# A change to a kernel

A Trainium2 kernel in raw Bass. Each change is traced through the code before it is run; then its result is given, and at the end why.

## The inputs

From the reference program:

~~~python
D_MODEL = 1024
BATCH = 1
SEQ = 512
DEPTH = 1
DEC_BATCH = 8
DEC_SEQ = 1
PAST_LEN = 256
PAGE_SIZE = 128
HEAD_DIM = 64
H_FOX = 8
H_NSA = 8
H_KV = 2
GQA_GROUP = H_NSA // H_KV
W_FOX = H_FOX * HEAD_DIM
W_NSA = H_NSA * HEAD_DIM
W_KV = H_KV * HEAD_DIM
D_FF = 2816
CMP_STRIDE = 16
CMP_LEN = 32
CMP_RATIO = CMP_LEN // CMP_STRIDE
CMP_HIDDEN = HEAD_DIM
SLC_LEN = 64
SLC_TOPN = 16
WINDOW = 512
ROPE_THETA = 10000.0
Q_BLOCK = 128
EPS = 1e-6
NEG = -1e30
FORCE_SCORE = 1e4
N_PAGES = PAST_LEN // PAGE_SIZE
N_POOL = (5 * DEC_BATCH * N_PAGES + 3) // 4
WIN_BUF = min(WINDOW, PAST_LEN)
IN_SPLITS = (W_FOX, W_FOX, W_FOX, H_FOX, W_NSA, 6 * W_KV, 3 * H_NSA)
IN_COLS = W_FOX * 3 + H_FOX + W_NSA + 6 * W_KV + 3 * H_NSA
kernel_name = 'hymba_fox_nsa_macaron_decode_step'
~~~

The reference program's inputs, by name, type and shape:

~~~text
x_prompt: float32 [1, 512, 1024]
x_sample: float32 [8, 1, 1024]
cache_fox_kv: float32 [1, 20, 128, 2, 8, 64]
cache_fox_logf: float32 [1, 20, 128, 8]
cache_nsa_kv: float32 [1, 20, 128, 4, 2, 64]
state_nsa_win_kv: float32 [1, 8, 256, 2, 2, 64]
page_table: int32 [8, 2]
g_ffn1_pre: float32 [1, 1024]
w_ffn1_gate: float32 [1, 1024, 2816]
w_ffn1_up: float32 [1, 1024, 2816]
w_ffn1_down: float32 [1, 2816, 1024]
g_ffn1_post: float32 [1, 1024]
g_mix_pre: float32 [1, 1024]
w_in: float32 [1, 1024, 2848]
b_fox_f: float32 [1, 8]
w_cmpk_1: float32 [1, 2048, 64]
w_cmpk_2: float32 [1, 64, 64]
pe_cmpk: float32 [1, 32, 64]
w_cmpv_1: float32 [1, 2048, 64]
w_cmpv_2: float32 [1, 64, 64]
pe_cmpv: float32 [1, 32, 64]
g_fox_out: float32 [1, 512]
g_nsa_out: float32 [1, 512]
w_out: float32 [1, 1024, 1024]
g_mix_post: float32 [1, 1024]
g_ffn2_pre: float32 [1, 1024]
w_ffn2_gate: float32 [1, 1024, 2816]
w_ffn2_up: float32 [1, 1024, 2816]
w_ffn2_down: float32 [1, 2816, 1024]
g_ffn2_post: float32 [1, 1024]
~~~

## The kernel

This version passes the check below. Parts that the changes do not touch are left out, as marked.

~~~python
from contextlib import ExitStack
import numpy as np
import concourse.bass as bass
from concourse import mybir
F32 = mybir.dt.float32
F32R = mybir.dt.float32r
BF16 = mybir.dt.bfloat16
I32 = mybir.dt.int32
ALU = mybir.AluOpType
ACT = mybir.ActivationFunctionType
AX = mybir.AxisListType
P = 128
D_MODEL, SEQ, DEC, PAST, PAGE = 1024, 512, 8, 256, 128
TOK = SEQ + DEC
HALF = TOK // 2
DH, HF, HN, HKV = 64, 8, 8, 2
D_FF = 2816
CMP_STRIDE, CMP_LEN = 16, 32
THETA, EPS, NEG = 10000.0, 1e-6, -1e30
KT = D_MODEL // P
FT = D_FF // P
QT = SEQ // P
SCALE = DH ** -0.5
GROUPS = (12, 10)
# ... lines 25 to 33 left out
ROWS = DEC * HF
WARM = (34, 28, 20)
HSQ_PE, HSS_AT = 4, 2
# ... lines 37 to 46 left out
N_SEG = X_PAGES * PAGE // CMP_STRIDE
# ... lines 48 to 52 left out
TILES = (["fg"] + ["fq"] * 4 + ["fk"] * 4 + ["fv"] * 4
         + ["nq"] * 4 + ["cmpk", "slck", "wink", "cmpv", "slcv", "winv"])
NPROJ = len(TILES)
ROPED = ("nq", "cmpk", "slck", "wink")
AUXED = ROPED + ("fg", "fv", "slcv", "winv")
STACKED = ("fq", "nq", "fk", "slck", "wink")
STORED = {5 + n: ("fox", n) for n in range(8)}
# ... lines 60 to 63 left out
GAINS = ["ffn1_pre", "ffn1_post", "mix_pre", "out", "mix_post", "ffn2_pre", "ffn2_post"]
FFN_ITEMS = 2 * FT + 2 * 2 * KT
IT_PROJ = FFN_ITEMS
IT_OUT = IT_PROJ + NPROJ
IT_F2 = IT_OUT + KT
N_ITEMS = IT_F2 + FFN_ITEMS
FFN_STEPS = FFN_ITEMS // 2
def const_columns():
    at, out = 0, {}
# ... lines 73 to 87 left out
        part = []
        for kind, g, size, _, gates in ffn_phases():
# ... lines 90 to 110 left out
    def __init__(self, phase, par, m=None, i=None):
        self.kind, self.g, self.size, before, gates = phase
        self.number, self.i, self.par = m, i, par
        self.m = m if i is None else i * 2 + (2 + par)
        self.M = self.m + before
        self.gate = self.m + gates
        self.offset = before + 2 + par
def run_ffn(eng, body):
    for phase in ffn_phases():
# ... lines 120 to 122 left out
        with eng.Fori(0, (size - 4) // 2) as i:
            for par in (0, 1):
                body(Step(phase, par, i=i))
        for m in (size - 2, size - 1):
            body(Step(phase, m % 2, m=m))
def layer_kernel(nc, I, O):
    with ExitStack() as ctx:
        made = {}
        def sem(name):
# ... lines 132 to 146 stand in the diff
        class Region:
            def __init__(self, start, size):
                self.at, self.end = start, start + size
            def put(self, name, shape, dt):
                here = self.at
                size = int(np.prod(shape[1:])) * (2 if dt == BF16 else 4)
                self.at += -(-size // 32) * 32
                assert self.at <= self.end, (name, self.at, self.end)
                return nc.alloc_sbuf_tensor_at(name, shape, dt, offset=here)
        cc, ncol = const_columns()
        kept = cc["causal"][0]
        tile_b = TOK * 4
        fixed = Region(base, 16384)
        C = fixed.put("consts", [P, kept], F32)
        gains = fixed.put("gains", [P, KT * len(GAINS) + 1], F32)
        R1 = fixed.put("token_rstd", [P, TOK], F32)
# ... lines 163 to 177 left out
        H = dense.put("H", [P, KT, TOK], F32)
        xh0 = dense.at
        XH = dense.put("XH", [P, KT, TOK], F32R)
        xl0 = dense.at
        XL = dense.put("XL", [P, KT, TOK], F32R)
        w_at = dense.at
        RAW = dense.put("RAW", [P, 2, 2, KT * P], F32)
        WH = dense.put("WH", [P, 2, KT * P], F32R)
        WL = dense.put("WL", [P, 2, KT * P], F32R)
        a0, asize = dense.end, base + room - dense.end
        ffn = Region(a0, asize)
        UH = ffn.put("UH", [P, GROUPS[0], TOK], F32R)
        UL = ffn.put("UL", [P, GROUPS[0], TOK], F32R)
        Y = ffn.put("Y", [P, KT, TOK], F32)
        GT = ffn.put("GT", [P, 2, TOK], F32)
        UT = ffn.put("UT", [P, 2, TOK], F32)
        ST = ffn.put("ST", [P, 2, TOK], F32)
# ... lines 195 to 200 stand in the diff
        KXN = att.put("KXN", [P, 4, SEQ], F32)
        VTN = att.put("VTN", [P, QT, 2 * P], F32)
        f0 = att.at
# ... lines 204 to 206 left out
        att.at = f0 + 24640
        p0 = att.at
        PTS = att.put("PTS", [P, PT_SLOTS, QT, P], F32)
        t0 = att.at
        TR = att.put("TR", [P, 4, TOK], F32)
        r0 = att.at
        PR = [att.put("PRB", [P, 4, SEQ], F32)]
        att.at = r0 + 4 * tile_b
        pa0 = att.at
# ... lines 216 to 229 left out
        rope = Region(r0, 4 * tile_b)
        RO = rope.put("RO", [P, 2, TOK], F32)
        RC = rope.put("RC", [P, TOK], F32)
        RS = rope.put("RS", [P, TOK], F32)
# ... lines 234 to 240 stand in the diff
        W1 = at("W1", [P, 2, SEGS, 2, DH], xh0 + HKV * X_PAGES * 2 * PAGE * 4)
        HG = at("HG", [P, 2, N_WIN - 1], xh0 + 8192)
        VF = [at("VF0", [P, 8, 512], xh0), at("VF1", [P, 8, 512], xh0 + 16384)]
        SCM = at("SCM", [P, QT, HN, 32], xh0)
        kf_b = -(-16 * NEWK // 32) * 32
        kf0 = xh0 + 66048 - 5 * kf_b
        KF = [at(f"KF{n}", [P, 4, NEWK], kf0 + kf_b * n if n < 5 else xh0 + 32768 + kf_b * (n - 5))
# ... lines 248 to 265 left out
        QBF = at("QBF", [P, 4, DEC * 32], f0)
        PCT = at("PCT", [P, 2, SEQ], f0 + 4096)
# ... lines 268 to 277 stand in the diff
        def const(name):
            a, b = cc[name]
            return C[:, a:b]
        ident, ones = const("ident"), const("ones")
        cos, sin = const("cos"), const("sin")
# ... lines 283 to 288 stand in the diff
            return ap.rearrange("p (a n) -> p a n", a=2)
        def row(t, n):
            if isinstance(n, int):
                return t[:, n, :]
            return t[:, bass.ds(n, 1), :].rearrange("p a n -> p (a n)")
        def view(ap, start, dims):
            return bass.AP(ap.tensor, ap.offset + start, [list(ap.ap[0])] + dims)
# ... lines 296 to 300 left out
        D_F = (0, len(dmas) - FFN_STEPS)
        IT_F = (0, IT_F2)
        def item_width(k):
            if IT_PROJ <= k < IT_F2:
                return KT * P
            M = (k if k < IT_PROJ else k - IT_F2) // 2
            for kind, g, size, before, _ in ffn_phases():
                if before <= M < before + size:
                    return (KT if kind == "gu" else GROUPS[g] // 2) * P
        w_raw = [sem("w_raw0"), sem("w_raw1")]
        w_hi, w_lo = sem("w_hi"), sem("w_lo")
        used = sem("items_used")
# ... lines 313 to 336 stand in the diff
                write(s.M * 2 + (IT_F[f] + 2 + e), (IT_F[f] + e) % 2, slot, count, j, width)
            return item, behind
# ... lines 339 to 349 left out
        POST = {"a": "ffn1_post", "b": "mix_post", "c": "ffn2_post"}
        def score_bank(v):
            return v % 4
        def scale_p(eng, tensor_scalar, u):
# ... lines 354 to 357 left out
            gate, times = (None, {}) if fox else (gates[:, i, c:c + 1], {"op1": ALU.mult})
# ... lines 359 to 373 left out
        def _(sp):
# ... lines 375 to 387 left out
            def stream_ffn(f, skip):
                for phase in ffn_phases():
                    kind, g, size, before, _ = phase
                    first = D_F[f] + before
# ... lines 392 to 394 left out
                    width = I["w_" + name].shape[-1]
# ... lines 396 to 403 left out
            sp.dma_start(gains[:, :], I["gains"]).then_inc(sem("gains_in"), 16)
            sp.dma_start(H[:, 0:2, :], I["x"][:, 0:2, :]).then_inc(sem("x_in0"), 16)
            stream(0, 1)
            for q in range(1, 4):
                sp.dma_start(H[:, 2 * q:2 * q + 2, :], I["x"][:, 2 * q:2 * q + 2, :]).then_inc(
# ... lines 409 to 412 left out
            sp.dma_start(O["win_old"], I["win_old"]).then_inc(sem("old_stored"), 16)
            stream_ffn(0, True)
# ... lines 415 to 421 stand in the diff
            page = [sp.value_load(pages[0:1, n:n + 1], min_val=0, max_val=N_POOL - 1) for n in range(NPAGE)]
            sp.wait_ge(used, IT_OUT)
            sp.wait_ge(w_hi, IT_OUT)
            sp.wait_ge(w_lo, IT_OUT)
            for n in (0, 1):
                for odd in (0, 1):
                    part = slice(64 * odd, 64 * odd + 64)
# ... lines 429 to 444 left out
            first = SEQ // PAGE
# ... lines 446 to 494 left out
            sp.wait_ge(sem("kf_scored"), 1)
            sp.dma_start(VW[:, :, :], I["win_v"]).then_inc(sem("vw_in"), 16)
# ... lines 497 to 503 stand in the diff
        def _(act):
            split, split_behind = splitter(act, "hi")
            def finished(s, t, par, number):
                if number is None or number >= 2:
                    act.wait_ge(sem("acc"), since("acc", s, t - 1))
                nc.scalar.activation(SQ[:, par, :], row(Y, t), ACT.Square).then_inc(sem("ysq"), 1)
                act.wait_ge(sem("ysq"), since("ysq", s, t + 1))
                g = KT * GAINS.index(POST[s])
                col = gains[:, bass.ds(t + g, 1)] if number is None else gains[:, t + g:t + g + 1]
                nc.scalar.activation(row(Y, t), row(Y, t), ACT.Copy, scale=col).then_inc(sem("yg"), 1)
            def rstd(s, kind, factor, dst, done):
                if s == "0":
                    nc.scalar.preload_act_table_set("natural_log_exp_and_others")
                act.wait_ge(sem(kind), since(kind, s, 1))
                e = 1 if factor == 4 else 0
                nc.scalar.activation(two(ST[:, 0, :]), halves(2), ACT.Ln, scale=factor / D_MODEL,
                                     bias=const("eps")[:, e:e + 1]).then_inc(sem(kind + "_ln"), 1)
                act.wait_ge(sem(kind + "_ln"), since(kind + "_ln", s, 1))
                nc.scalar.activation(dst, ST[:, 0, :], ACT.Exp, scale=-0.5).then_inc(sem(done), 1)
            def operands(s, name, arrived):
                for t in range(KT):
                    arrived(t)
                    nc.scalar.activation(XH[:, t, :], H[:, t, :], ACT.Copy, scale=gain(name, t)).then_inc(
# ... lines 527 to 545 stand in the diff
                        act.wait_ge(sem("evac"), since("evac", f, st.M * 2 + 1))
                        if st.number is None or st.gate >= 2:
                            act.wait_ge(sem("hid"), since("hid", f, st.gate - 1))
                        nc.scalar.activation(ST[:, st.par, :], GT[:, st.par, :], ACT.Silu).then_inc(
                            sem("silu"), 1)
                    split_behind(f, st, 1)
                    if st.kind == "gu":
                        act.wait_ge(sem("hid"), since("hid", f, st.gate + 1))
                        nc.scalar.copy(row(UH, st.m), HT[:, st.par, :]).then_inc(sem("hid_hi"), 1)
                    elif st.g == 1:
                        act.wait_ge(sem("evac"), since("evac", f, st.M * 2 + 2))
# ... lines 557 to 560 left out
            def arrived(t):
# ... lines 562 to 613 left out
            def softplus():
                act.wait_ge(sem("lf_abs"), 1)
                nc.scalar.activation(LF[2][32:40, :], LF[1][32:40, :], ACT.Exp, scale=-1.0).then_inc(
                    sem("lf_exp"), 1)
                act.wait_ge(sem("lf_exp"), 1)
                nc.scalar.activation(LF[3][32:40, :], LF[2][32:40, :], ACT.Ln,
                                     bias=ones[32:40, 0:1]).then_inc(sem("lf_ln"), 1)
            def forget_out():
                act.wait_ge(sem("lf_done"), 1)
                act.dma_start(O["logf"], LF[4][32:40, :]).then_inc(sem("lf_stored"), 16)
                act.wait_ge(sem("new_cleared"), 1)
# ... lines 625 to 631 stand in the diff
                    if kind != "fg" and kind not in ROPED:
                        stacks(j)
# ... lines 634 to 673 left out
                                     bias=const("eps")[:, 0:1]).then_inc(sem("oss_ln"), 1)
# ... lines 675 to 680 left out
                    sem("xhi"), 1)
# ... lines 682 to 758 left out
                output_log(g)
            for g in (0, 1):
# ... lines 761 to 774 stand in the diff
            chain = {}
            def link(ins, name="dve_chain"):
                chain[name] = chain.get(name, 0) + 1
                ins.then_inc(sem(name), 1)
                dve.wait_ge(sem(name), chain[name])
            def low(s, name, t):
                dve.wait_ge(sem("xhi"), since("xhi", s, t + 1))
                src = OT if s == "o" else H
                nc.vector.scalar_tensor_tensor(out=XL[:, t, :], in0=src[:, t, :], scalar=gain(name, t),
                                               in1=XH[:, t, :], op0=ALU.mult, op1=ALU.subtract).then_inc(
                    sem("xlo"), 1)
            def token_rstd(s):
                dve.wait_ge(sem("hsq"), since("hsq", s, KT))
                link(nc.vector.tensor_tensor(Y[:, 4:6, :], Y[:, 4:6, :], Y[:, 6:8, :], ALU.add))
# ... lines 789 to 817 stand in the diff
                        nc.vector.tensor_tensor(two(UT[:, st.par, :]), halves(1), two(R1[:, :]),
                                                ALU.mult).then_inc(sem("evac"), 1)
                        split_behind(f, st, 1)
                        dve.wait_ge(sem("silu"), since("silu", f, st.gate + 1))
                        dve.wait_ge(sem("evac"), since("evac", f, st.M * 2 + 2))
                        if st.number is None or st.gate >= 2:
                            dve.wait_ge(sem("hid_lo"), since("hid_lo", f, st.gate - 1))
                        nc.vector.tensor_tensor(HT[:, st.par, :], ST[:, st.par, :], UT[:, st.par, :],
# ... lines 826 to 831 stand in the diff
                    else:
                        nc.vector.tensor_tensor(two(row(Y, st.m)), two(row(Y, st.m)), halves(st.par),
                                                ALU.add).then_inc(sem("evac"), 2)
                    split_behind(f, st, 1)
                run_ffn(dve, body)
            split(0)
# ... lines 838 to 844 left out
            def rope_part(j):
# ... lines 846 to 853 left out
                before = [i for i in STORED if TILES[i] in ROPED and of_kind(i, ROPED) == r - 2]
# ... lines 855 to 902 left out
            def project():
                for j in range(NPROJ + 1):
                    if j < NPROJ:
                        dve.wait_ge(used, IT_PROJ + j + 1)
                        if j >= 4:
# ... lines 908 to 911 left out
                                dve.wait_ge(sem("stack_hi"), of_kind(old, STACKED) + 1)
                            if TILES[old] in AUXED:
# ... lines 914 to 924 stand in the diff
                        if TILES[j] not in ROPED:
                            stacks(j)
# ... lines 927 to 1119 left out
            dve.wait_ge(sem("lf_new"), 1)
            dve.wait_ge(sem("turned_out"), of_kind(NPROJ, ("fg", "fv", "slcv", "winv")))
            attention()
# ... lines 1123 to 1134 stand in the diff
        @block.gpsimd
        def _(pool):
            nc.gpsimd.memset(fg_new[:, :], 0.0)
            nc.gpsimd.memset(cumb[:, :], 0.0).then_inc(sem("new_cleared"), 1)
            def accumulate(s, t, par, number):
                if number == KT - 1:
                    return
                pool.wait_ge(sem("ysq"), since("ysq", s, t + 1))
                if number == 0:
                    nc.gpsimd.tensor_copy(ACC[:, :], SQ[:, 0, :]).then_inc(sem("acc"), 1)
                    return
                pool.wait_ge(sem("acc"), since("acc", s, t))
                nc.gpsimd.tensor_tensor(ACC[:, :], ACC[:, :], SQ[:, par, :], ALU.add).then_inc(
                    sem("acc"), 1)
            def ffn(f, s):
                def body(st):
                    if st.kind == "gu":
                        pool.wait_ge(sem("hid_hi"), since("hid_hi", f, st.gate + 1))
                        nc.gpsimd.tensor_tensor(row(UL, st.m), HT[:, st.par, :], row(UH, st.m),
                                                ALU.subtract).then_inc(sem("hid_lo"), 1)
# ... lines 1155 to 1161 left out
                        pool.wait_ge(sem("projected"), j + 1)
# ... lines 1163 to 1222 left out
        def _(pe):
            def ready(k):
                pe.wait_ge(w_hi, k + 1)
                pe.wait_ge(w_lo, k + 1)
            def products(par, n, xh, xl, slot, first=True, last=True, kt0=0, arrived=None):
                for kt in range(n):
                    if arrived:
                        arrived(kt)
                    cols = slice(kt * P, kt * P + P)
                    for p, (w, x) in enumerate(((WH, xh), (WH, xl), (WL, xh))):
                        for half in (0, 1):
                            q = nc.tensor.matmul(ps[:, 2 * slot + half, 0:HALF], w[:, par, cols],
                                                 x[:, kt0 + kt, half * HALF:(half + 1) * HALF],
                                                 start=first and kt == 0 and p == 0,
                                                 stop=last and kt == n - 1 and p == 2)
                q.then_inc(used, 1)
            def all_partitions(src, slot, start=True, stop=True):
                for half in (0, 1):
                    q = nc.tensor.matmul(ps[:, 2 * slot + half, 0:HALF], ones,
                                         src[:, half * HALF:(half + 1) * HALF], start=start, stop=stop)
                return q
            def keep_warm(count, bank=7):
                for _ in range(count):
                    nc.tensor.matmul(ps[:, bank, :], cumb[:, 0:P], cumb[:, :], start=True, stop=True)
            def first_operands(s, kt):
                if kt >= KT - HSQ_PE:
                    t = kt - (KT - HSQ_PE)
                    if t == 0 and s == "0":
                        pe.wait_ge(sem("consts_in"), 16)
                    pe.wait_ge(sem("hsq"), since("hsq", s, t + 1))
                    all_partitions(Y[:, t, :], 2, start=t == 0, stop=False)
                pe.wait_ge(sem("xlo"), since("xlo", s, kt + 1))
            def token_squares(s, kt):
# ... lines 1256 to 1270 stand in the diff
                        if not first:
                            pe.wait_ge(sem("evac"), since("evac", f, st.M * 2 - (2 if known == 0 else 1)))
                        products(IT_F[f] % 2, KT, XH, XL, 0,
                                 arrived=(lambda kt: first_operands(before, kt)) if first else None)
                        ready(k + 1)
                        if not first:
                            pe.wait_ge(sem("evac"), since("evac", f, st.M * 2))
                        products((IT_F[f] + 1) % 2, KT, XH, XL, 1,
                                 arrived=(lambda kt: token_squares(before, kt)) if first else None)
                        return
                    n = GROUPS[st.g] // 2
                    if known == 0:
                        pe.wait_ge(sem("evac"), since("evac", f, st.M * 2 - 1))
# ... lines 1284 to 1289 stand in the diff
                            arrived = lambda kt, e=e: pe.wait_ge(sem("hid_lo"), since("hid_lo", f, hidden + e * n + kt + 1))
                        ready(k + e)
# ... lines 1292 to 1302 stand in the diff
                    return
                src = TR[:, j % 4, :]
                pe.wait_ge(sem("projected"), j + 1)
                if kind in ROPED:
                    if of_kind(j, ROPED):
                        pe.wait_ge(sem("rope_sin"), of_kind(j, ROPED))
                    for half in (0, 1):
                        q = nc.tensor.matmul(ps[:, 6 + half, 0:HALF], const("rot"),
                                             src[:, half * HALF:(half + 1) * HALF], start=True, stop=True)
                    q.then_inc(sem("turned"), 1)
                    return
                n = of_kind(j, ("fg", "fv", "slcv", "winv"))
                if n:
                    pe.wait_ge(sem("turned_out"), n)
                if kind != "fg":
                    nc.tensor.transpose(ps[0:DEC, 5, 0:P], src[:, SEQ:TOK], ident)
                for i in range(QT):
# ... lines 1320 to 1333 stand in the diff
                W = P * (i + 1)
                if v >= 4:
                    pe.wait_ge(sem("att_exp"), v - 2)
                for j in (0, 1):
                    h, part = unit(v + j)[1], slice(64 * j, 64 * j + 64)
                    QX, KX, k = (QXF, KXF, h // 2) if fox else (QXN, KXN, 2 * br + h // 4)
                    nc.tensor.matmul(ps[:, score_bank(v + j), 0:W], QX[part, h // 2, i * P:i * P + P], KX[part, k, 0:W],
                                     start=True, stop=False, skip_group_check=True)
                for j in (0, 1):
                    h, bank = unit(v + j)[1], ps[:, score_bank(v + j), :]
# ... lines 1344 to 1569 left out
            pe.wait_ge(sem("projected"), NPROJ)
# ... lines 1571 to 1574 left out
            def by_groups(t):
                for g in (0, 1):
                    if t == 1:
                        pe.wait_ge(sem("oss_ln"), g + 1)
                    slot = 2 * (t % 2) + g
                    for kt in range(4 * g, 4 * g + 4):
                        if t == 0:
                            pe.wait_ge(sem("xlo"), since("xlo", "o", kt + 1))
                        cols = slice(kt * P, kt * P + P)
# ... lines 1584 to 1588 left out
                    if t == 0 and g == 0:
                        pe.wait_ge(sem("oacc"), 3)
                        pe.wait_ge(sem("o_new"), 2)
                        all_partitions(OACC[:, 0, :], 2).then_inc(sem("oss"), 1)
                        pe.wait_ge(sem("att_out"), 8)
                        pe.wait_ge(sem("oacc"), 5)
                        all_partitions(OACC[:, 1, :], 3, stop=False)
# ... lines 1596 to 1609 stand in the diff
    pos = np.concatenate([np.arange(SEQ), np.full(DEC, PAST)]).astype(np.float32)
    ang = np.tile(inv, P // (DH // 2))[:, None] * pos[None, :]
    rot = np.zeros((P, P), np.float32)
    for m in range(P):
        low = m % DH < DH // 2
        rot[m + (DH // 2 if low else -(DH // 2)), m] = -1.0 if low else 1.0
# ... lines 1616 to 1630 left out
        for part in range(3):
# ... lines 1632 to 1637 left out
        "eps": np.tile([EPS, 4 * EPS], (P, 1)),
# ... lines 1639 to 1643 left out
    def get(name):
        return np.asarray(x[name])
    def items(w):
        k, n = w.shape
        return w.reshape(k // P, P, n // P, P).transpose(2, 1, 0, 3)
# ... lines 1649 to 1651 left out
    cols = [get("g_" + n)[0].reshape(KT, P).T for n in ("ffn1_pre", "ffn1_post", "mix_pre")]
    cols.append(np.concatenate([get("g_fox_out")[0], get("g_nsa_out")[0]]).reshape(KT, P).T)
    cols += [get("g_" + n)[0].reshape(KT, P).T for n in ("mix_post", "ffn2_pre", "ffn2_post")]
    bias = np.zeros((P, 1), np.float32)
# ... lines 1656 to 1658 left out
        gu = np.stack([items(get(f"w_ffn{f}_gate")[0]), items(get(f"w_ffn{f}_up")[0])], axis=2)
# ... lines 1660 to 1674 left out
    tiles = [fg, w[:, 0:fox], w[:, nq:kv]] + [w[:, kv + P * n:kv + P * n + P] for n in order]
# ... lines 1676 to 1699 left out
OUTPUTS = {"y": (P, KT, TOK), "fox": (8, P, TOK), "logf": (HF, TOK), "nsa": (4, P, TOK), "win": (2, P, TOK),
           "win_old": (DEC * PAST, 2 * P)}
def kernel(**inputs):
# ... lines 1703 to 1706 left out
    I = {n: nc.dram_tensor(f"in_{n}", a.shape, mybir.dt.from_np(a.dtype), kind="ExternalInput").ap()
         for n, a in arrays.items()}
    O = {n: nc.dram_tensor(f"out_{n}", s, F32, kind="ExternalOutput").ap() for n, s in OUTPUTS.items()}
# ... lines 1710 to 1726 left out
~~~

## The check

Each version is built for the chip and then run in the instruction-level simulator with its race detector on. The run must end, and the outputs must be finite and agree with the reference within bounds. A version can fail by a data race, a semaphore race, a deadlock, NaN or inf, wrong values, a read of memory that it has not written, or a refusal by the build. The simulator fills memory that was never written with NaN and refuses most reads of bytes that still belong to an earlier tile.

## Change 1, to the kernel above

~~~diff
--- before.py
+++ after.py
@@ -132,15 +132,25 @@
             if name not in made:
                 made[name] = ctx.enter_context(nc.semaphore(name))
             return made[name]
-        signals = {"xhi": (KT, "0aob"), "xlo": (KT, "0aob"), "hsq": (KT, "0ab"), "hacc": (1, "0ab"),
-                   "hss": (1, "0ab"), "hss_ln": (1, "0ab"), "rstd": (1, "0ab"),
-                   "ysq": (KT, "abc"), "yg": (KT, "abc"), "normed": (KT, "abc"), "mixed": (KT, "abc"),
-                   "acc": (KT - 1, "abc"), "yss": (1, "abc"), "yss_ln": (1, "abc"), "yrstd": (1, "abc"),
-                   "evac": (2 * FFN_STEPS, (0, 1)), "silu": (FT, (0, 1)), "hid": (FT, (0, 1)),
-                   "hid_hi": (FT, (0, 1)), "hid_lo": (FT, (0, 1))}
+        two_halves = {"0": KT, "a": 2 * KT, "o": KT, "b": 2 * KT, "c": 2 * KT}
+        last_halved, once = dict.fromkeys("abc", KT + 1), {"0": 1, "a": 2, "b": 2, "c": 2}
+        ffns = {0: 1, 1: 1}
+        def stages(names, counts, times=1):
+            return {n: times * counts[n] for n in names}
+        signals = {"xhi": stages("0aob", two_halves), "xlo": stages("0aob", two_halves),
+                   "hsq": stages("0ab", two_halves), "hacc": stages("0ab", once), "hss": stages("0ab", once),
+                   "hss_ln": stages("0ab", once), "rstd": stages("0ab", once),
+                   "ysq": last_halved, "yg": last_halved, "normed": stages("abc", two_halves),
+                   "mixed": stages("abc", two_halves), "acc": dict.fromkeys("abc", KT - 1),
+                   "yss": stages("abc", once), "yss_ln": stages("abc", once), "yrstd": stages("abc", once),
+                   "evac": stages((0, 1), ffns, 2 * FFN_STEPS - 2), "silu": stages((0, 1), ffns, FT),
+                   "hid": stages((0, 1), ffns, FT), "hid_hi": stages((0, 1), ffns, FT),
+                   "hid_lo": stages((0, 1), ffns, FT)}
         def since(name, stage, n):
-            each, stages = signals[name]
-            return n + each * stages.index(stage)
+            for s, each in signals[name].items():
+                if s == stage:
+                    return n
+                n += each
         base = 16640
         room = nc.sbuf_usable_end // 32 * 32 - base - 512
         ctx.enter_context(nc.sbuf_tensor("reserved", [P, room // 4], F32))
@@ -195,6 +205,9 @@
         HT = ffn.put("HT", [P, 2, TOK], F32)
         SQ = ffn.put("SQ", [P, 2, TOK], F32)
         ACC = ffn.put("ACC", [P, TOK], F32)
+        early = [(ffn.put(f"EH{n}", [P, KT * P], F32R), ffn.put(f"EL{n}", [P, KT * P], F32R)) for n in (0, 1)]
+        early.append(tuple(nc.alloc_sbuf_tensor_at(name, [P, KT * P], F32R, offset=o)
+                           for name, o in (("EH2", a0 + 10 * tile_b), ("EL2", a0 + 22 * tile_b))))
         att = Region(a0, asize)
         OT = att.put("OT", [P, 8, TOK], F32)
         QXN = att.put("QXN", [P, 4, SEQ], F32)
@@ -234,7 +247,7 @@
         fgr = Region(p0, 12288)
         LF = [fgr.put(f"LF{i}", [P, TOK], F32) for i in range(5)]
         cum_hi = fgr.put("cum_hi", [P, SEQ], BF16)
-        late = nc.alloc_sbuf_tensor_at("late", [P, P + HF * P], F32, offset=pa0)
+        late = nc.alloc_sbuf_tensor_at("late", [P, P + HF * P], F32, offset=a0)
         def at(name, shape, offset):
             return nc.alloc_sbuf_tensor_at(name, shape, F32, offset=offset)
         X = at("X", [P, HKV, X_PAGES, 2, PAGE], xh0)
@@ -268,10 +281,10 @@
         KW = at("KW", [P, DEC, NEWK], f0 + 8192)
         VS = at("VS", [P, NPAGE, P], f0 + 8192 + 4 * DEC * NEWK)
         KD = at("KD", [P, DEC, NEWK], t0)
-        on = Region(t0, 4 * tile_b)
-        OR = on.put("OR", [P, 2, TOK], F32)
+        on = Region(t0 + 2 * tile_b, 2 * tile_b)
+        OR = at("OR", [P, 2, TOK], a0 + 14 * tile_b)
         OACC = on.put("OACC", [P, 2, TOK], F32)
-        OU = at("OU", [P, 2, TOK], pa0)
+        OU = at("OU", [P, 2, TOK], a0 + 12 * tile_b)
         osq = Region(f0 + 8192, 3 * tile_b)
         OSQ = osq.put("OSQ", [P, 3, TOK], F32)
         ps = ctx.enter_context(nc.psum_tensor("ps", [P, 8, 512], F32))
@@ -283,6 +296,8 @@
         def gain(name, t):
             n = KT * GAINS.index(name) + t
             return gains[:, n:n + 1]
+        def columns(h):
+            return slice(h * HALF, (h + 1) * HALF)
         def halves(slot):
             return ps[:, 2 * slot:2 * slot + 2, 0:HALF]
         def two(ap):
@@ -313,24 +328,40 @@
         def raw_behind(f, s, e):
             d = D_F[f] + 1 + s.offset
             return d % 2, s.i * 16 + 16 * (d // 2 + 1), e
+        def border(k):
+            for first in (IT_PROJ, IT_F2):
+                if isinstance(k, int) and first <= k < first + 5:
+                    return k - first
+            return None
+        def weight_tiles(k, par):
+            if border(k) in (0, 1, 2):
+                return [t[:, :] for t in early[border(k)]]
+            return WH[:, par, :], WL[:, par, :]
         def splitter(eng, part):
             def write(k, par, slot, count, j, width):
-                if not isinstance(k, int) or k >= 2:
+                if border(k) is not None:
+                    eng.wait_ge(used, k - border(k) - (0, 0, 0, 0, 1)[border(k)] - (4 if border(k) < 3 else 0))
+                elif not isinstance(k, int) or k >= 2:
                     eng.wait_ge(used, k - 1)
+                hi, lo = weight_tiles(k, par)
                 if part == "hi":
                     eng.wait_ge(w_raw[slot], count)
-                    nc.scalar.copy(WH[:, par, 0:width], RAW[:, slot, j, 0:width]).then_inc(w_hi, 1)
+                    nc.scalar.copy(hi[:, 0:width], RAW[:, slot, j, 0:width]).then_inc(w_hi, 1)
                 else:
                     eng.wait_ge(w_hi, k + 1)
-                    nc.vector.tensor_tensor(WL[:, par, 0:width], RAW[:, slot, j, 0:width],
-                                            WH[:, par, 0:width], ALU.subtract).then_inc(w_lo, 1)
+                    nc.vector.tensor_tensor(lo[:, 0:width], RAW[:, slot, j, 0:width],
+                                            hi[:, 0:width], ALU.subtract).then_inc(w_lo, 1)
             def item(k):
                 if k < N_ITEMS:
                     d, j = where[k]
                     write(k, k % 2, d % 2, 16 * (d // 2 + 1), j, item_width(k))
             def behind(f, s, e):
+                if f == 1 and s.kind == "gu" and s.g == 0 and s.number == 0:
+                    return
                 if s.number is not None:
                     item(IT_F[f] + 2 * s.M + 2 + e)
+                    if f == 0 and s.M == FFN_STEPS - 1 and e == 1:
+                        item(IT_PROJ + 2)
                     return
                 slot, count, j = raw_behind(f, s, e)
                 width = (KT if s.kind == "gu" else GROUPS[s.g] // 2) * P
@@ -415,7 +446,7 @@
             n_in = (NPROJ + 1) // 2
             mid = FFN_STEPS
             stream(mid, 3)
-            sp.wait_ge(sem("rstd"), since("rstd", "a", 1))
+            sp.wait_ge(sem("rstd"), since("rstd", "a", 2))
             sp.dma_start(late[:, :], I["consts"][:, kept:ncol]).then_inc(sem("late_in"), 16)
             stream(mid + 3, n_in - 3)
             sp.wait_ge(sem("pages_in"), 16)
@@ -497,7 +528,11 @@
             sp.wait_ge(sem("d_ot"), 2)
             stream(mid + n_in, KT // 2)
             stream_ffn(1, False)
-            sp.wait_ge(sem("y_stored"), 16 * KT)
+            for h in (0, 1):
+                for t in range(KT):
+                    sp.wait_ge(sem("mixed"), since("mixed", "c", h * KT + t + 1))
+                    sp.dma_start(O["y"][:, t, columns(h)], H[:, t, columns(h)]).then_inc(sem("y_stored"), 16)
+            sp.wait_ge(sem("y_stored"), 16 * 2 * KT)
             sp.wait_ge(sem("lf_stored"), 16)
             sp.wait_ge(sem("old_stored"), 16)
         @block.scalar
@@ -527,19 +562,55 @@
                         sem("xhi"), 1)
                     nc.scalar.activation(Y[:, t, :], H[:, t, :], ACT.Square).then_inc(sem("hsq"), 1)
                 rstd(s, "hss", 1, R1[:, :], "rstd")
+            def half_rstd(s, h, kind, factor, dst, done):
+                act.wait_ge(sem(kind), since(kind, s, h + 1))
+                e = 1 if factor == 4 else 0
+                nc.scalar.activation(ST[:, 0, columns(h)], ps[:, 4 + h, 0:HALF], ACT.Ln, scale=factor / D_MODEL,
+                                     bias=const("eps")[:, e:e + 1]).then_inc(sem(kind + "_ln"), 1)
+                act.wait_ge(sem(kind + "_ln"), since(kind + "_ln", s, h + 1))
+                nc.scalar.activation(dst[:, columns(h)], ST[:, 0, columns(h)], ACT.Exp, scale=-0.5).then_inc(
+                    sem(done), 1)
+            def half_finished(s, h):
+                t = KT - 1
+                act.wait_ge(sem("last_out"), 2 * "abc".index(s) + h + 1)
+                if h == 0:
+                    act.wait_ge(sem("acc"), since("acc", s, t - 1))
+                nc.scalar.activation(SQ[:, t % 2, columns(h)], Y[:, t, columns(h)], ACT.Square).then_inc(sem("ysq"), 1)
+                act.wait_ge(sem("ysq"), since("ysq", s, KT + h))
+                g = KT * GAINS.index(POST[s]) + t
+                nc.scalar.activation(Y[:, t, columns(h)], Y[:, t, columns(h)], ACT.Copy,
+                                     scale=gains[:, g:g + 1]).then_inc(sem("yg"), 1)
             def after(s, name):
-                rstd(s, "yss", 4 if s in "ac" else 1, GT[:, 0, :], "yrstd")
+                factor = 4 if s in "ac" else 1
+                first = {"a": IT_PROJ, "b": IT_F2, "c": None}[s]
+                half_finished(s, 0)
+                half_rstd(s, 0, "yss", factor, GT[:, 0, :], "yrstd")
                 if name is None:
+                    half_finished(s, 1)
+                    half_rstd(s, 1, "yss", factor, GT[:, 0, :], "yrstd")
                     return
-                operands(s, name, lambda t: act.wait_ge(sem("mixed"), since("mixed", s, t + 1)))
+                for h in (0, 1):
+                    for t in range(KT):
+                        act.wait_ge(sem("mixed"), since("mixed", s, h * KT + t + 1))
+                        nc.scalar.activation(XH[:, t, columns(h)], H[:, t, columns(h)], ACT.Copy,
+                                             scale=gain(name, t)).then_inc(sem("xhi"), 1)
+                        nc.scalar.activation(Y[:, t, columns(h)], H[:, t, columns(h)], ACT.Square).then_inc(
+                            sem("hsq"), 1)
+                        if h == 0 and t == 1:
+                            half_finished(s, 1)
+                        elif h == 0 and t == 5:
+                            half_rstd(s, 1, "yss", factor, GT[:, 0, :], "yrstd")
+                        elif h == 1 and t == 3:
+                            split(first + 3)
+                        elif h == 1 and t == 5:
+                            half_rstd(s, 0, "hss", 1, R1[:, :], "rstd")
+                half_rstd(s, 1, "hss", 1, R1[:, :], "rstd")
             def ffn(f, s):
                 def body(st):
                     if st.kind == "down" and st.g == 1 and st.number == 0:
                         nc.scalar.preload_act_table_set("natural_log_exp_and_others")
                     split_behind(f, st, 0)
                     if st.kind == "down" and st.number == KT - 1 and st.g == 1:
-                        act.wait_ge(sem("evac"), since("evac", f, st.M * 2 + 2))
-                        finished(s, st.m, st.par, st.number)
                         split_behind(f, st, 1)
                         return
                     if st.kind == "gu":
@@ -625,7 +696,7 @@
                 nc.scalar.copy(fg_new[32:40, :], LF[4][32:40, SEQ:TOK]).then_inc(sem("lf_new"), 1)
             def project():
                 for j in range(NPROJ):
-                    if j + 2 < NPROJ:
+                    if 2 <= j < NPROJ - 2:
                         split(IT_PROJ + j + 2)
                     act.wait_ge(sem("projected"), j + 1)
                     kind = TILES[j]
@@ -761,14 +832,13 @@
                 output_rstd(g)
             for t in range(KT):
                 split(IT_OUT + t + 2)
-                act.wait_ge(sem("ydone_b"), t + 1)
-                finished("b", t, t % 2, t)
+                if t < KT - 1:
+                    act.wait_ge(sem("ydone_b"), t + 1)
+                    finished("b", t, t % 2, t)
+            split(IT_F2 + 2)
             after("b", "ffn2_pre")
             ffn(1, "c")
             after("c", None)
-            for t in range(KT):
-                act.wait_ge(sem("mixed"), since("mixed", "c", t + 1))
-                act.dma_start(O["y"][:, t, :], H[:, t, :]).then_inc(sem("y_stored"), 16)
         @block.vector
         def _(dve):
             split, split_behind = splitter(dve, "lo")
@@ -789,29 +859,58 @@
                 nc.vector.tensor_tensor(Y[:, 4, :], Y[:, 4, :], Y[:, 5, :], ALU.add).then_inc(
                     sem("hacc"), 1)
                 dve.wait_ge(sem("rstd"), since("rstd", s, 1))
+            def last_out(s, h):
+                t, c = KT - 1, columns(h)
+                if h == 0:
+                    dve.wait_ge(sem("half_done"), "abc".index(s) + 1)
+                else:
+                    dve.wait_ge(used, {"a": IT_PROJ, "b": IT_F2, "c": N_ITEMS}[s])
+                if s == "b":
+                    nc.vector.tensor_tensor(Y[:, t, c], ps[:, 4 + h, 0:HALF], OR[:, 0, c], ALU.mult)
+                    link(nc.vector.tensor_tensor(OU[:, t % 2, c], ps[:, 6 + h, 0:HALF], OR[:, 1, c], ALU.mult))
+                    q = nc.vector.tensor_tensor(Y[:, t, c], Y[:, t, c], OU[:, t % 2, c], ALU.add)
+                else:
+                    q = nc.vector.tensor_tensor(Y[:, t, c], Y[:, t, c], ps[:, 2 + h, 0:HALF], ALU.add)
+                q.then_inc(sem("last_out"), 1)
             def after(s, name):
-                dve.wait_ge(sem("yrstd"), since("yrstd", s, 1))
-                for t in range(KT + 2):
-                    if t < KT:
-                        dve.wait_ge(sem("yg"), since("yg", s, t + 1))
-                        if t >= 2:
-                            dve.wait_ge(sem("mixed"), since("mixed", s, t - 1))
-                        nc.vector.tensor_tensor(UT[:, t % 2, :], Y[:, t, :], GT[:, 0, :], ALU.mult).then_inc(
-                            sem("normed"), 1)
-                    if 1 <= t <= KT:
-                        dve.wait_ge(sem("normed"), since("normed", s, t))
-                        nc.vector.tensor_tensor(H[:, t - 1, :], H[:, t - 1, :], UT[:, (t - 1) % 2, :],
-                                                ALU.add).then_inc(sem("mixed"), 1)
-                    if t >= 2 and name:
-                        low(s, name, t - 2)
+                first = {"a": IT_PROJ, "b": IT_F2, "c": None}[s]
+                last_out(s, 0)
+                for h in (0, 1):
+                    c, n = columns(h), h * KT
+                    dve.wait_ge(sem("yrstd"), since("yrstd", s, h + 1))
+                    for t in range(KT + 2):
+                        if t < KT:
+                            dve.wait_ge(sem("yg"), since("yg", s, t + 1 if t < KT - 1 else KT + h))
+                            if n + t >= 2:
+                                dve.wait_ge(sem("mixed"), since("mixed", s, n + t - 1))
+                            nc.vector.tensor_tensor(UT[:, t % 2, c], Y[:, t, c], GT[:, 0, c], ALU.mult).then_inc(
+                                sem("normed"), 1)
+                        if 1 <= t <= KT:
+                            dve.wait_ge(sem("normed"), since("normed", s, n + t))
+                            nc.vector.tensor_tensor(H[:, t - 1, c], H[:, t - 1, c], UT[:, (t - 1) % 2, c],
+                                                    ALU.add).then_inc(sem("mixed"), 1)
+                        if h == 0 and t == 2:
+                            last_out(s, 1)
+                        if t >= 2 and name:
+                            dve.wait_ge(sem("xhi"), since("xhi", s, n + t - 1))
+                            nc.vector.scalar_tensor_tensor(out=XL[:, t - 2, c], in0=H[:, t - 2, c],
+                                                           scalar=gain(name, t - 2), in1=XH[:, t - 2, c], op0=ALU.mult,
+                                                           op1=ALU.subtract).then_inc(sem("xlo"), 1)
+                        if h == 1 and t == 7 and name:
+                            split(first + 3)
+                    if name:
+                        dve.wait_ge(sem("hsq"), since("hsq", s, n + KT))
+                        link(nc.vector.tensor_tensor(Y[:, 4:6, c], Y[:, 4:6, c], Y[:, 6:8, c], ALU.add))
+                        nc.vector.tensor_tensor(Y[:, 4, c], Y[:, 4, c], Y[:, 5, c], ALU.add).then_inc(sem("hacc"), 1)
                 if name:
-                    token_rstd(s)
+                    dve.wait_ge(sem("rstd"), since("rstd", s, 2))
             def ffn(f, s):
                 def body(st):
                     k = st.M * 2 + IT_F[f]
                     if st.kind == "gu":
                         dve.wait_ge(used, k + 1)
-                        nc.vector.tensor_tensor(two(GT[:, st.par, :]), halves(0), two(R1[:, :]),
+                        nc.vector.tensor_tensor(two(GT[:, st.par, :]), halves(3 if f == 1 and st.number == 1 and st.g == 0
+                                                                              else 0), two(R1[:, :]),
                                                 ALU.mult).then_inc(sem("evac"), 1)
                         split_behind(f, st, 0)
                         dve.wait_ge(used, k + 2)
@@ -826,6 +925,9 @@
                                                 ALU.mult).then_inc(sem("hid"), 1)
                         return
                     split_behind(f, st, 0)
+                    if st.g == 1 and st.number == KT - 1:
+                        split_behind(f, st, 1)
+                        return
                     dve.wait_ge(used, k + 2)
                     if st.g == 0:
                         nc.vector.tensor_copy(two(row(Y, st.m)), halves(st.par)).then_inc(sem("evac"), 2)
@@ -914,11 +1016,13 @@
                                 dve.wait_ge(sem("turned"), of_kind(old, AUXED) + 1)
                             if TILES[old] == "fg":
                                 dve.wait_ge(sem("turned_out"), 1)
-                        nc.vector.tensor_tensor(two(TR[:, j % 4, :]), halves(j % 2), two(R1[:, :]),
+                        nc.vector.tensor_tensor(two(TR[:, j % 4, :]), halves(3 if j == 2 else j % 2), two(R1[:, :]),
                                                 ALU.mult).then_inc(sem("projected"), 1)
+                    if j == 2:
+                        split(IT_PROJ + j + 2)
                     if j > 0 and TILES[j - 1] in ROPED:
                         rope_part(j - 1)
-                    if j < NPROJ - 2:
+                    if 2 < j < NPROJ - 2:
                         split(IT_PROJ + j + 2)
                     if j < NPROJ:
                         dve.wait_ge(sem("projected"), j + 1)
@@ -1123,12 +1227,14 @@
             low("o", "out", 7)
             split(IT_OUT + 1)
             dve.wait_ge(sem("orstd"), 2)
-            for t in range(KT):
+            for t in range(KT - 1):
                 dve.wait_ge(used, IT_OUT + t + 1)
                 nc.vector.tensor_tensor(two(Y[:, t, :]), halves(2 * (t % 2)), two(OR[:, 0, :]), ALU.mult)
                 link(nc.vector.tensor_tensor(two(OU[:, t % 2, :]), halves(2 * (t % 2) + 1), two(OR[:, 1, :]), ALU.mult))
                 nc.vector.tensor_tensor(Y[:, t, :], Y[:, t, :], OU[:, t % 2, :], ALU.add).then_inc(sem("ydone_b"), 1)
                 split(IT_OUT + t + 2)
+            split(IT_F2 + 1)
+            split(IT_F2 + 2)
             after("b", "ffn2_pre")
             ffn(1, "c")
             after("c", None)
@@ -1256,15 +1362,57 @@
                 if kt == HSS_AT:
                     pe.wait_ge(sem("hacc"), since("hacc", s, 1))
                     all_partitions(Y[:, HSQ_PE, :], 2, start=False).then_inc(sem("hss"), 1)
-            def output_squares(s):
-                pe.wait_ge(sem("acc"), since("acc", s, KT - 1))
-                all_partitions(ACC[:, :], 2, stop=False)
-                pe.wait_ge(sem("ysq"), since("ysq", s, KT))
-                all_partitions(SQ[:, (KT - 1) % 2, :], 2, start=False).then_inc(sem("yss"), 1)
+            def half_sums(s, h):
+                bank, c = ps[:, 4 + h, 0:HALF], columns(h)
+                if h == 0:
+                    pe.wait_ge(sem("acc"), since("acc", s, KT - 1))
+                pe.wait_ge(sem("ysq"), since("ysq", s, KT + h))
+                nc.tensor.matmul(bank, ones, ACC[:, c], start=True, stop=False)
+                nc.tensor.matmul(bank, ones, SQ[:, (KT - 1) % 2, c], start=False, stop=True).then_inc(sem("yss"), 1)
+            def half_product(hi, lo, col, x, kt, bank, h, start, stop):
+                cols = slice(col * P, col * P + P)
+                for p, (w, v) in enumerate(((hi, XH if x else UH), (hi, XL if x else UL), (lo, XH if x else UH))):
+                    q = nc.tensor.matmul(ps[:, bank, 0:HALF], w[:, cols], v[:, kt, columns(h)],
+                                         start=start and p == 0, stop=stop and p == 2)
+                return q
+            def border_products(s, first):
+                tiles = [weight_tiles(first + n, None) for n in range(3)]
+                def part(n, kt, h):
+                    return half_product(*tiles[n], kt, True, kt, 2 * (0, 1, 3)[n] + h, h, kt == 0, kt == KT - 1)
+                for n in range(3):
+                    ready(first + n)
+                for h in (0, 1):
+                    for kt in range(KT):
+                        pe.wait_ge(sem("xlo"), since("xlo", s, h * KT + kt + 1))
+                        for n in range(3 if h == 0 or kt < 4 else 2):
+                            q = part(n, kt, h)
+                            if h == 1 and kt == KT - 1:
+                                q.then_inc(used, 1)
+                        if kt >= KT - HSQ_PE:
+                            t = kt - (KT - HSQ_PE)
+                            nc.tensor.matmul(ps[:, 4 + h, 0:HALF], ones, Y[:, t, columns(h)], start=t == 0, stop=False)
+                        if h == 1 and kt == 2:
+                            half_token_squares(s, 0)
+                for kt in range(4, KT):
+                    q = part(2, kt, 1)
+                q.then_inc(used, 1)
+                half_token_squares(s, 1)
+            def half_token_squares(s, h):
+                pe.wait_ge(sem("hacc"), since("hacc", s, h + 1))
+                nc.tensor.matmul(ps[:, 4 + h, 0:HALF], ones, Y[:, HSQ_PE, columns(h)], start=False, stop=True).then_inc(
+                    sem("hss"), 1)
             def ffn(f, before, s):
                 def body(st):
                     k = st.M * 2 + IT_F[f]
                     known = st.number
+                    if st.kind == "gu" and st.g == 0 and f == 1 and known in (0, 1):
+                        if known == 0:
+                            border_products(before, k)
+                            return
+                        ready(k + 1)
+                        pe.wait_ge(sem("evac"), since("evac", f, st.M * 2))
+                        products((IT_F[f] + 1) % 2, KT, XH, XL, 1)
+                        return
                     if st.kind == "gu":
                         first = known == 0 and st.g == 0
                         ready(k)
@@ -1284,6 +1432,23 @@
                     else:
                         pe.wait_ge(sem("evac"), since("evac", f, st.M * 2 - 2))
                     hidden = sum(GROUPS[:st.g])
+                    if st.g == 1 and known == KT - 1:
+                        for h in (0, 1):
+                            for e in (0, 1):
+                                if h == 0:
+                                    ready(k + e)
+                                par = (IT_F[f] + e) % 2
+                                for kt in range(n):
+                                    q = half_product(WH[:, par, :], WL[:, par, :], kt, False, e * n + kt, 2 * st.par + h, h,
+                                                     e == 0 and kt == 0, e == 1 and kt == n - 1)
+                                if h == 1:
+                                    q.then_inc(used, 1)
+                                    if e == 0:
+                                        half_sums(s, 0)
+                            if h == 0:
+                                q.then_inc(sem("half_done"), 1)
+                        half_sums(s, 1)
+                        return
                     for e in (0, 1):
                         arrived = None
                         if known == 0:
@@ -1292,11 +1457,9 @@
                         products((IT_F[f] + e) % 2, n, UH, UL, st.par, first=e == 0, last=e == 1, kt0=e * n,
                                  arrived=arrived)
                 run_ffn(pe, body)
-                output_squares(s)
             pe.wait_ge(sem("new_cleared"), 1)
             keep_warm(WARM[0])
             ffn(0, "0", "a")
-            keep_warm(WARM[1])
             def turn(j):
                 kind = TILES[j]
                 if kind not in AUXED:
@@ -1320,14 +1483,17 @@
                     q = nc.tensor.transpose(ps[:, 4, i * P:i * P + P], src[:, i * P:i * P + P], ident)
                 q.then_inc(sem("turned"), 1)
             def project():
-                for j in range(NPROJ):
+                border_products("a", IT_PROJ)
+                pe.wait_ge(sem("projected"), 2)
+                turn(0)
+                for j in range(3, NPROJ):
                     ready(IT_PROJ + j)
-                    if j >= 2:
-                        pe.wait_ge(sem("projected"), j - 1)
-                    arrived = {0: lambda kt: first_operands("a", kt), 1: lambda kt: token_squares("a", kt)}.get(j)
-                    products((IT_PROJ + j) % 2, KT, XH, XL, j % 2, arrived=arrived)
-                    if j > 0:
-                        turn(j - 1)
+                    pe.wait_ge(sem("projected"), j - 1)
+                    products((IT_PROJ + j) % 2, KT, XH, XL, j % 2)
+                    if j == 3:
+                        pe.wait_ge(sem("projected"), 3)
+                        turn(1)
+                    turn(j - 1)
                 turn(NPROJ - 1)
             def scores(v):
                 fox, _, br, i, _ = unit(v)
@@ -1596,14 +1762,24 @@
                         pe.wait_ge(sem("osq"), 8)
                         all_partitions(OSQ[:, 2, :], 3, start=False).then_inc(sem("oss"), 1)
                 q.then_inc(used, 1)
-            for t in range(KT):
+            for t in range(KT - 1):
                 ready(IT_OUT + t)
                 if t >= 2:
                     pe.wait_ge(sem("ydone_b"), t - 1)
                 by_groups(t)
-            pe.wait_ge(sem("ydone_b"), KT)
-            output_squares("b")
-            keep_warm(WARM[1])
+            ready(IT_OUT + KT - 1)
+            pe.wait_ge(sem("ydone_b"), KT - 2)
+            par = (IT_OUT + KT - 1) % 2
+            for h in (0, 1):
+                for kt in range(KT):
+                    q = half_product(WH[:, par, :], WL[:, par, :], kt, True, kt, 4 + 2 * (kt // 4) + h, h, kt % 4 == 0,
+                                     kt % 4 == 3)
+                    if h == 1 and kt == 3:
+                        half_sums("b", 0)
+                if h == 0:
+                    q.then_inc(sem("half_done"), 1)
+            q.then_inc(used, 1)
+            half_sums("b", 1)
             ffn(1, "b", "c")
 def positions():
     inv = (np.float32(THETA) ** (-np.arange(DH // 2, dtype=np.float32) / np.float32(DH // 2))).astype(np.float32)
~~~

### Trace

1. The hunks, in order.
   - `signals`/`since`: counts become per-stage dicts.
   - `early`: six new 4096-byte tiles, EH0/EL0 and EH1/EL1 after ACC, EH2/EL2 over UH/UL rows 10 and 11.
   - `late` moves from pa0 to a0; OR moves to a0+14 tile_b and OU to a0+12 tile_b.
   - `columns`, `border` and `weight_tiles` are new; the splitter has new `used` waits.
   - SP waits for `rstd` a 2 and now stores y by halves.
   - ACT and DVE get half-column versions of the normalisation between stages; `last_out` and `half_done` are new semaphores.
   - PE: `border_products`, `half_sums`, a half-ordered last down step and last output tile, and a new start of `project`.

2. Item numbers. FFN_ITEMS = 44+32 = 76, NPROJ = 23, so IT_PROJ = 76, IT_OUT = 99, IT_F2 = 107, N_ITEMS = 183, FFN_STEPS = 38.

3. Are the `used` waits strong enough? Items 76, 77 and 78 wait for 72 and write early tiles. Item 79 waits for 76; WH[1] was last read by item 75. Item 80 waits for 80-4-1 = 75; WH[0] was last read by item 74, because 76 and 78 are elsewhere. Item 81 waits for 80 (79 done). At the other border, 107 to 109 wait for 103, 110 for 107 (WH[0], item 106), 111 for 106 (WH[1], item 105), and 112 for 111 (item 110). All are exact.

4. Is each item split once and in order? On ACT, the last down step gives 76, 77, 78; `after` gives 79; `project` j=2..20 gives 80..98. DVE matches, with j==2 giving 80. In the output part ACT does 101..108, then 109, then 110 in `after`. DVE does 101..107, 108, 109, then 110. `behind` returns for f=1 number 0, and number 1 gives 111 and 112. No item is lost or repeated.

5. Tile memory, with tile_b = 2080. UH is a0+0..24960, UL ..49920, Y ..66560, GT/UT/ST/HT/SQ/ACC ..89440, EH0..EL1 ..105824. EH2 is 20800..24896 and EL2 is 45760..49856. At `used` 72 group 1 uses ten rows only, and group 0's down products ended at item 39, so rows 10 and 11 are free. At border b, OU is 24960..29120 and OR 29120..33280, clear of EH2, and EL2 ends before Y. OSQ (45312..51552) overlaps EL2, but its sum precedes the first output increment of `used`, and the split waits for 103.

6. Do projection outputs land on early tiles still being read? DVE's first TR write follows its wait on `rstd` a 2. That needs `hss` 2, whose matmul comes after every border product on PE; the Trainium skill states that matmuls complete in program order. Closed whatever the left-out PT_SLOTS is.

7. Does `late` at a0 meet OT? It is 4608 bytes over OT rows 0 to 2. Its readers are in left-out lines. Its old place pa0 is where further attention buffers begin and where OU also sat, which suggests a load consumed early, but the printed lines do not decide it. UH's readers there have ended by `rstd` a 2. The region limit also depends on left-out lines.

8. OR and OU cover KXN and VTN. OR is written after `oss`, a PE matmul issued after the attention matmuls. Printed readers of KXN are on PE, so this is ordered.

9. Counts. `evac` gives 2 per step except the last: 74 = 2*38-2. `ysq` and `yg` give 7 full plus 2 halves = 9 = KT+1. DVE waits `t + 1 if t < KT - 1 else KT + h`, that is 8 and then 9. `acc` stays 7. `xhi`, `xlo`, `hsq` are 8 for "0", 16 for a and b; `hacc`, `hss` and `rstd` are 1 for "0", then 2. `mixed` reaches 16 per stage. All agree.

10. PSUM in the last down step: st.par = 1, so half 0 is bank 2 and half 1 bank 3. `last_out(s,0)` reads bank 2 after `half_done`, while PE writes bank 3. The sums use banks 4 and 5. The slot was freed by the wait `evac` M*2-2 = 72. For b, the last tile uses banks 4 and 6, then 5 and 7. `half_sums("b", 0)` overwrites bank 4 only after `ysq` 8, which follows `last_out` reading it. Bank 5 follows `ysq` 9 likewise.

11. Border groups use banks 0/1, 2/3 and 6/7, with squares in 4/5. Can one group's start clear another? Each open group has its own bank; the third tile's half 1 stays open in bank 7 with nothing else starting there. DVE reads slot 3 for j==2 and for f=1 number 1. PE's next slot-1 write waits `projected` 2 or `evac` 2. Closed.

12. PE reads squares Y[:,0..3] with no `hsq` wait. At kt=4 it waits `xlo` 5, which follows `xhi` 5. ACT issued square 0 before that activation, and the skill describes ScalarE as strict FIFO. That alone does not state completion order, so is it accepted? The passing output code relies on the same form on VectorE, a Y write without increment covered by the next instruction's `link`. For kt=7, square 3 precedes `xhi` 5 to 8. This is the thinnest ordering.

13. XH at border b: ACT overwrites columns 0 after `mixed` 1, hence after `yrstd` 1 and `half_sums("b", 0)`, issued after all half-0 products. Half-1 products read only columns 1, whose overwrite needs `yrstd` 2. XL is the same.

14. Deadlock on stage a. PE at half 1, e=0 waits `ysq` 8; ACT gives it from `last_out` 1, which needs only `half_done`. DVE then needs `yrstd` 1 and issues `last_out(s,1)` at t=2. ACT reaches `half_finished(s,1)` after `mixed` 2, issued at DVE t=2 before `last_out`. ACT at t=5 waits `yss` 2 from PE alone. In half 1, ACT splits 79 at t=3, before DVE's split at t=7. `hss` 1 needs `xlo` 11 and `hacc` 1, both reachable. Stage c has the same order without operands.

15. `project` on PE waits `projected` 2 before `turn(0)`. DVE would block only if its j=0 part needed `turned` 1; the printed lines show such waits at j>=4 only, and the rest is left out. For j=3, slot 1 waits `projected` 2; j=4 takes slot 0 with `projected` 3.

16. Does the half-width y store race? Each DMA waits `mixed` h*8+t+1 and reads columns DVE no longer writes. Only the total 16*16 is awaited, so shared counting does no harm. Operands: fp32 matmuls on ACC, SQ and Y, F32R tiles on both sides of the half products, all from SBUF into one bank of 260 columns. Legal.

17. Weighing. No printed line leads to a fault. The riskiest new access is PE reading Y squares without `hsq`, closed by `xlo` kt+1 behind later ACT work; next come `late` over OT and the space limit, both partly unseen. The forecast is a pass.

Verdict before the run: it passes the check (chance of passing: 77 in 100).

### Result

The version passed the check. It also gave the right result on a Trainium2 chip.

## Why change 1 passed

A near version deadlocked:

~~~text
DeadlockException: Deadlock detected!
simulate(): machine quiescent with 44 timeline(s) still parked — deadlock:
  core 0 I-1020: parked on SemWait { wait: SyncWait { sync_type: semaphore, id: 102, ant_name: Some("w_hi"), wait_mode: sem_ge_reg, wait_value: None, wait_reg: Some("SP_tmp_1017") }, receive_overhead_ns: 0 }
  core 0 I-10993: parked on SemWait { wait: SyncWait { sync_type: semaphore, id: 149, ant_name: Some("evac"), wait_mode: sem_ge_imm, wait_value: Some(78), wait_reg: None }, receive_overhead_ns: 29 }
~~~

From that version to this one:

~~~diff
--- before.py
+++ after.py
@@ -144,5 +144,5 @@
                    "mixed": stages("abc", two_halves), "acc": dict.fromkeys("abc", KT - 1),
                    "yss": stages("abc", once), "yss_ln": stages("abc", once), "yrstd": stages("abc", once),
-                   "evac": stages((0, 1), ffns, 2 * FFN_STEPS), "silu": stages((0, 1), ffns, FT),
+                   "evac": stages((0, 1), ffns, 2 * FFN_STEPS - 2), "silu": stages((0, 1), ffns, FT),
                    "hid": stages((0, 1), ffns, FT), "hid_hi": stages((0, 1), ffns, FT),
                    "hid_lo": stages((0, 1), ffns, FT)}
~~~

The stage bases are the easiest place to break. The last down step no longer increments `evac`: under `if st.g == 1 and st.number == KT - 1:` DVE splits and returns. So FFN 0 raises `evac` by 2 in 37 of its 38 steps, 74 in all, and FFN 1 must count from there. `"evac": stages((0, 1), ffns, 2 * FFN_STEPS - 2)` gives 74.

The near version kept `2 * FFN_STEPS`, a base of 76. In FFN 1's first step DVE raises `evac` to 76, then waits for `silu`. ACT gives `silu` only after `since("evac", f, st.M * 2 + 1)`, which was 77, so DVE never reaches its own wait for 78. PE's wait for its second step is `since("evac", f, st.M * 2)` with M = 1, 78. Neither ACT's wait nor PE's can be met. The message names `evac` with wait value 78. It does not name the engine, but PE's is the one wait for 78 that the code reaches, so I-10993 is likely PE's. SP's wait on `w_hi` is likely downstream: the splits stop, so the weight stream stops.

The deciding rule comes from the code: a stage's base must equal the increments actually issued in earlier stages. The message confirms the number.

The trace in hindsight. The forecast was right. Step 9 decided it: "74 = 2*38-2" matches the increments left after the skipped one, the very constant the near version had wrong. It did not follow that base into FFN 1's waits.

Step 3 is false in "All are exact". Items 76 to 78 wait for 72, though the rows under EH2 and EL2 are free from 40; items 107 to 109 wait for 103, though the early tiles were last read by item 78 and the printed later readers of memory under them, such as the OSQ sum, come before the first output increment, at 100. Those waits are safe but loose.

Steps 6, 7, 8 and 15 rested partly on left-out lines. The pass settles for the simulator, and the correct chip run supports, `late` over OT, the space limit and `turn(0)` after `projected` 2. Step 12's completion order was left unproved in the trace; the pass settles it for the simulator.

To carry over. When a change drops an increment from one step of a stage whose semaphore runs on into a later stage, recount that stage's total and work out the later stage's first wait with it.
